# A change to a kernel

A Trainium2 kernel in Tile. Each change is traced through the code before it is run; then its result is given, and at the end why.

## The inputs

From the reference program:

~~~python
D_MODEL = 2048
BATCH = 1
SEQ = 256
DEPTH = 2
DEC_BATCH = 8
DEC_SEQ = 1
PAST_LEN = 2048
PAGE_SIZE = 128
N_META = 16
N_MIXERS = 2
N_POOL_LAYERS = (DEPTH + 1) // 2
N_RET_LAYERS = DEPTH // 2
POOL_WINDOWS = (2, 4, 8, 16)
POOL_GROUPS = len(POOL_WINDOWS)
POOL_GROUP_DIM = D_MODEL // POOL_GROUPS
POOL_BUF = max(POOL_WINDOWS) - 1
RET_HEADS = 8
RET_DK = D_MODEL // RET_HEADS
RET_DV = 2 * RET_DK
RET_VDIM = RET_HEADS * RET_DV
RET_IN = 2 * D_MODEL + 2 * RET_VDIM
RET_CHUNK = 128
ROPE_BASE = 10000.0
D_FF = 4 * D_MODEL
EPS = 1e-6
kernel_name = "pool_retention_hybrid_step"
_drawn_inputs = setup_inputs
def setup_inputs(seed: int = 0) -> dict:
    key = jax.random.key(seed)
    ks = jax.random.split(key, 16)
    f32 = jnp.float32
    nrm = lambda k, shp, sc: jax.random.normal(k, shp, f32) * sc
    return {
        "x_prompt": nrm(ks[0], (BATCH, SEQ, D_MODEL), 1.0),
        "x_sample": nrm(ks[1], (DEC_BATCH, DEC_SEQ, D_MODEL), 1.0),
        "state_pool": nrm(ks[2], (N_POOL_LAYERS, DEC_BATCH, POOL_BUF, D_MODEL), 1.0),
        "state_ret": nrm(ks[3], (N_RET_LAYERS, DEC_BATCH, RET_HEADS, RET_DK, RET_DV), 0.5),
        "meta_tokens": nrm(ks[4], (N_META, D_MODEL), 1.0),
        "pool_norm": 1.0 + nrm(ks[5], (N_POOL_LAYERS, D_MODEL), 0.02),
        "pool_w": nrm(ks[6], (N_POOL_LAYERS, POOL_GROUPS, POOL_GROUP_DIM, POOL_GROUP_DIM), POOL_GROUP_DIM ** -0.5),
        "pool_scale": 1.0 + nrm(ks[7], (N_POOL_LAYERS, D_MODEL), 0.02),
        "ret_norm": 1.0 + nrm(ks[8], (N_RET_LAYERS, D_MODEL), 0.02),
        "ret_w_in": nrm(ks[9], (N_RET_LAYERS, D_MODEL, RET_IN), D_MODEL ** -0.5),
        "ret_w_out": nrm(ks[10], (N_RET_LAYERS, RET_VDIM, D_MODEL), RET_VDIM ** -0.5),
        "mlp_norm": 1.0 + nrm(ks[11], (DEPTH, D_MODEL), 0.02),
        "mlp_w_up": nrm(ks[12], (DEPTH, D_MODEL, D_FF), D_MODEL ** -0.5),
        "mlp_w_down": nrm(ks[13], (DEPTH, D_FF, D_MODEL), D_FF ** -0.5),
        "final_norm": 1.0 + nrm(ks[14], (D_MODEL,), 0.02),
    }
def setup_inputs(seed=0):
    import zlib
    import numpy as np
    out = dict(_drawn_inputs(seed))
    spreads = {}
    factors = {'pool_norm': 2.749,
     'pool_scale': 3.403,
     'final_norm': 21.303,
     'mlp_norm': 8.0,
     'ret_w_out': 6.845}
    for name, (base, spread) in spreads.items():
        noise = np.random.default_rng([zlib.crc32(name.encode()), seed]).standard_normal(out[name].shape)
        drawn = base * np.exp(spread * noise) if base else spread * noise
        out[name] = __import__('jax').numpy.asarray(drawn.astype(out[name].dtype))
    for name, factor in factors.items():
        out[name] = (out[name] * factor).astype(out[name].dtype)
    return out
~~~

## The kernel

This version passes the check below.

~~~python
from contextlib import ExitStack
import numpy as np
import concourse.bass as bass
import concourse.tile as tile
from concourse import mybir
from concourse._compat import with_exitstack
from concourse.masks import make_identity
F32 = mybir.dt.float32
F32R = mybir.dt.float32r
AF = mybir.ActivationFunctionType
ALU = mybir.AluOpType
PSUM = bass.MemoryType.PSUM
P = 128
D = 2048
KT = D // P
NMETA = 16
NTOK = 272
NS = 8
C = NTOK + NS
CQ = C - NMETA
H = 8
DK = 256
DV = 512
FF = 8192
NBLK = FF // D
WINS = (2, 4, 8, 16)
EPS = 1e-6
LG = np.log1p(-np.exp2(-5.0 - np.arange(H, dtype=np.float32))).astype(np.float32).astype(np.float64)
GAMMA = [float(np.float32(np.exp(x))) for x in LG]
JT = ((0, 128, 0, 256), (128, 128, 112, 144), (256, 16, 240, 16))
DC = 416
RT = (128, 128, 96)
BC = 288
TB = 113
TC = 226
NC = 8 + NTOK - TC
RAWB = 3
YB = 2
WARM = 52
HALF = KT // 2
def tail_units(h):
    gs = [("g", h, i) for i in range(4)]
    os_ = [("o", h - 1, i) for i in range(4)] if h > 0 else []
    if h == H - 2:
        return gs
    if h == H - 1:
        return gs + [("o", h - 2, i) for i in range(4)] + os_
    return [x for i in range(4) for x in gs[i:i + 1] + os_[i:i + 1]]
def unit_order():
    order = [("pool", g, 0) for g in range(4)]
    def mlp(i):
        for b in range(NBLK):
            order.extend((f"up{i}", b * KT + n, 0) for n in range(KT))
            order.extend((f"down{i}", b, n) for n in range(KT))
    mlp(0)
    for h in range(H):
        for kind, cnt in (("v", 4), ("k", 2), ("q", 2)):
            order.extend((kind, h, i) for i in range(cnt))
        order.extend(tail_units(h))
    order.extend(("o", H - 1, i) for i in range(4))
    mlp(1)
    return order
ORDER = unit_order()
POOLED = frozenset(u for u, (k, h, _) in enumerate(ORDER)
                   if (k, h) in {("o", H - 2), ("o", H - 3)})
@with_exitstack
def trunk_step(ctx: ExitStack, tc: tile.TileContext, wst, xT_d, xtok_d, spool_d, xc_d, xs_d, gains_d, gB_d, band_d, cs_d,
               dec_d, kvec_d, sret_d, y_d, upt_d, ups_d, rp_d, rs_d):
    nc = tc.nc
    pers = ctx.enter_context(tc.tile_pool(name="pers", bufs=1))
    wraw = ctx.enter_context(tc.tile_pool(name="wraw", bufs=RAWB))
    wsp = ctx.enter_context(tc.tile_pool(name="wsp", bufs=4))
    tmp = ctx.enter_context(tc.tile_pool(name="tmp", bufs=2))
    pmm = ctx.enter_context(tc.tile_pool(name="pmm", bufs=4, space=PSUM))
    patt = ctx.enter_context(tc.tile_pool(name="patt", bufs=3, space=PSUM))
    pst = ctx.enter_context(tc.tile_pool(name="pst", bufs=1, space=PSUM))
    xT = pers.tile([P, KT, C], F32, name="xT")
    XH = [pers.tile([P, C], F32R, name=f"xh{k}") for k in range(KT)]
    XL = [pers.tile([P, C], F32R, name=f"xl{k}") for k in range(KT)]
    gains = pers.tile([P, 6, KT], F32, name="gains")
    ones = pers.tile([P, P], F32, name="ones")
    mean_d = pers.tile([P, 1], F32, name="mean_d")
    mean_v = pers.tile([P, 1], F32, name="mean_v")
    rstd = pers.tile([P, C], F32, name="rstd")
    ssq = pers.tile([P, C], F32, name="ssq")
    ident = pers.tile([P, P], F32, name="ident")
    e0 = pers.tile([P, 1], F32, name="e0")
    state = {"load": 0, "conv": 0, "mm": 0}
    raws, splits = {}, {}
    def load_unit():
        u = state["load"]
        if u >= len(ORDER):
            return
        state["load"] = u + 1
        t = wraw.tile([P, KT, P], F32, tag="raw", name=f"raw{u}")
        nc.sync.dma_start(out=t, in_=wst[u])
        raws[u] = t
    def conv_unit():
        u = state["conv"]
        if u >= len(ORDER):
            return
        state["conv"] = u + 1
        raw = raws.pop(u)
        parts = []
        for s in range(2):
            wh = wsp.tile([P, HALF, P], F32R, tag="wh", name=f"wh{u}_{s}")
            wl = wsp.tile([P, HALF, P], F32R, tag="wl", name=f"wl{u}_{s}")
            src = raw[:, s * HALF:(s + 1) * HALF, :]
            nc.scalar.copy(out=wh, in_=src)
            eng = nc.gpsimd if s == 1 and u in POOLED else nc.vector
            eng.tensor_tensor(out=wl, in0=src, in1=wh.bitcast(F32), op=ALU.subtract)
            parts.append((wh, wl))
        splits[u] = parts
        load_unit()
    def begin_unit(kind):
        u = state["mm"]
        assert ORDER[u][0] == kind, (ORDER[u], kind)
        state["mm"] = u + 1
        while state["conv"] < u + 2 and state["conv"] < len(ORDER):
            conv_unit()
        return splits.pop(u)
    def mm_acc(ps, parts, base, rhs_h, rhs_l, cols):
        n = len(rhs_h)
        for z, rhs in ((0, rhs_h), (1, rhs_h), (0, rhs_l)):
            for k in range(n):
                s, kk = divmod(base + k, HALF)
                nc.tensor.matmul(ps, parts[s][z][:, kk, :], rhs[k][:, cols], start=(rhs is rhs_h and z + k == 0),
                                 stop=(rhs is rhs_l and k == n - 1))
    def mm_tile(n):
        return pmm.tile([P, 512], F32, tag="mm", name="mm")[:, :n]
    def prep(n, gi, cols, split=True):
        w = cols.stop - cols.start
        x = xT[:, n, cols]
        g = gains[:, gi, n:n + 1]
        if split:
            nc.scalar.activation(out=XH[n][:, cols], in_=x, func=AF.Copy, scale=g)
        if n == 0:
            nc.scalar.activation(out=ssq[:, cols], in_=x, func=AF.Square)
        else:
            sq = tmp.tile([P, C], F32, tag="sq", name="sq")
            nc.scalar.activation(out=sq[:, :w], in_=x, func=AF.Square)
            if n < KT - 1:
                nc.gpsimd.tensor_tensor(out=ssq[:, cols], in0=ssq[:, cols], in1=sq[:, :w], op=ALU.add)
            else:
                state["sq"] = sq
        if split:
            nc.vector.scalar_tensor_tensor(out=XL[n][:, cols], in0=x, scalar=g, in1=XH[n][:, cols].bitcast(F32),
                                           op0=ALU.mult, op1=ALU.subtract)
        else:
            nc.scalar.activation(out=x, in_=x, func=AF.Copy, scale=g)
    def rsqrt(a, s):
        r, t, o = s
        nc.scalar.activation(out=r, in_=a, func=AF.Sqrt)
        nc.vector.reciprocal(r, r)
        nc.vector.tensor_tensor(out=t, in0=r, in1=r, op=ALU.mult)
        nc.vector.tensor_tensor(out=t, in0=t, in1=a, op=ALU.mult)
        nc.vector.scalar_tensor_tensor(out=t, in0=t, scalar=-3.0, in1=r, op0=ALU.add, op1=ALU.mult)
        nc.vector.tensor_scalar_mul(o, t, -0.5)
    def token_rstd(parts, w, mean):
        nj = 4 if w == C else 3
        nt = w // nj
        ps = pst.tile([P, 512], F32, tag="st", name="st")
        for j in range(nj):
            for i, a in enumerate(parts):
                nc.tensor.matmul(ps[:nt, j:j + 1], a[:, j * nt:(j + 1) * nt], mean, start=(i == 0),
                                 stop=(i == len(parts) - 1))
        s = tmp.tile([P, 4, 4], F32, tag="rs", name="rs")
        a, r, t, o = [s[:nt, i, :nj] for i in range(4)]
        nc.vector.tensor_scalar_add(a, ps[:nt, :nj], EPS)
        rsqrt(a, (r, t, o))
        dg = tmp.tile([P, C], F32, tag="dg", name="dg", bufs=1)
        dg3 = dg[:nt, :w].rearrange("p (j t) -> p j t", j=nj)
        nc.vector.tensor_tensor(out=dg3, in0=ident[:nt, :nt].unsqueeze(1).to_broadcast([nt, nj, nt]),
                                in1=o.unsqueeze(2).to_broadcast([nt, nj, nt]), op=ALU.mult)
        return dg[:nt, :w]
    def spread(dg, w):
        ps = pst.tile([P, 512], F32, tag="st", name="sp")[:, :w]
        nc.tensor.matmul(ps, ones[:dg.shape[0]], dg, start=True, stop=True)
        return ps
    def residual_rstd(cols):
        w = cols.stop - cols.start
        return token_rstd([ssq[:, cols], state["sq"][:, :w]], w, mean_d)
    def set_rstd(dg, cols):
        nc.scalar.copy(out=rstd[:, cols], in_=spread(dg, cols.stop - cols.start))
    ALL = slice(0, C)
    QC = slice(NMETA, C)
    with tc.tile_pool(name="pp", bufs=1) as pp, tc.tile_pool(name="pd", bufs=1) as pd:
        hw = D // 2
        xTf = xT.rearrange("p a b -> p (a b)")
        junk, junk2 = xTf[:, 0:hw], xTf[:, hw:D]
        NR = NC + 7 * NS
        xa, xb, xc, u2 = [pp.tile([P, D], F32, name=n) for n in ("xa", "xb", "xc", "u2")]
        xs = pp.tile([P, DV], F32, name="xs")
        band = pp.tile([P, 4, BC], F32, name="band")
        for dst, src in ((xc[:NC], xc_d[:NC]), (xa, xtok_d[0:P]), (xb, xtok_d[TB:TB + P]), (band, band_d), (u2[:NC], gB_d),
                         (xc[NC:NR], xc_d[NC:]), (xs[8:], xs_d), (gains, gains_d)):
            nc.sync.dma_start(out=dst, in_=src)
        load_unit()
        nc.vector.memset(ones, 1.0)
        nc.vector.memset(mean_d, 1.0 / D)
        nc.vector.memset(mean_v, 1.0 / DV)
        make_identity(nc, ident)
        nc.vector.memset(e0, 0.0)
        nc.vector.memset(e0[0:1, :], 1.0)
        warm = patt.tile([P, 512], F32, tag="att", name="warm")
        for _ in range(WARM):
            nc.tensor.matmul(warm[:, :P], ones, ones, start=True, stop=True)
        st = pp.tile([P, 3, 6], F32, name="st")
        nc.scalar.activation(out=st[:, 0, 5:6], in_=ones[:, 0:1], func=AF.Sqrt)
        for j, (x, r, c0, c1) in enumerate(((xc, NC, 241, 272), (xa, P, 0, 128), (xb, P, 128, 241))):
            s = st[:r, j]
            x = x[:r]
            nc.scalar.activation(out=junk[:r], in_=x[:, :hw], func=AF.Square, accum_out=s[:, 0:1])
            nc.vector.tensor_tensor_reduce(out=junk2[:r], in0=x[:, hw:], in1=x[:, hw:], op0=ALU.mult, op1=ALU.add,
                                           scale=1.0, scalar=0.0, accum_out=s[:, 1:2])
            nc.vector.tensor_tensor(out=s[:, 0:1], in0=s[:, 0:1], in1=s[:, 1:2], op=ALU.add)
            nc.vector.tensor_scalar(out=s[:, 1:2], in0=s[:, 0:1], scalar1=1.0 / D, scalar2=EPS, op0=ALU.mult,
                                    op1=ALU.add)
            rsqrt(s[:, 1:2], [s[:, i:i + 1] for i in (2, 3, 4)])
            nc.vector.tensor_scalar_mul(band[:r, :, c0:c1], band[:r, :, c0:c1], s[:, 4:5])
            if j == 2:
                for q in range(4):
                    qs = slice(q * DV, (q + 1) * DV)
                    nc.vector.scalar_tensor_tensor(out=xc[:NS, qs], in0=u2[:NS, qs], scalar=st[:NS, 0, 4:5],
                                                   in1=xc[:NS, qs], op0=ALU.mult, op1=ALU.mult)
                nc.vector.tensor_copy(xs[:NS], xc[:NS, D - DV:])
                nc.gpsimd.tensor_tensor(out=u2[:NC], in0=u2[:NC], in1=xc[:NC], op=ALU.mult)
                nc.gpsimd.tensor_scalar(out=u2[:NC], in0=u2[:NC], scalar1=st[:NC, 0, 4:5], scalar2=None, op0=ALU.mult)
        for q in range(4):
            nc.sync.dma_start(out=xT[:, 4 * q:4 * q + 4], in_=xT_d[:, 4 * q:4 * q + 4])
        for _ in range(RAWB - 1):
            load_unit()
        conv_unit()
        conv_unit()
        DH = pd.tile([P, KT, C], F32R, name="DH")
        DL = pd.tile([P, KT, C], F32R, name="DL")
        dh, dl = [[t[:, f, :] for f in range(KT)] for t in (DH, DL)]
        for f in range(KT):
            w = f // 4
            fs = slice(f * P, (f + 1) * P)
            ps = patt.tile([P, 512], F32, tag="att", name="dps")[:, :C]
            nc.tensor.matmul(ps[:, 0:128], xa[:, fs], band[:, w, 0:128], start=True, stop=True)
            nc.tensor.matmul(ps[:, 128:241], xb[:, fs], band[:, w, 128:241], start=True, stop=True)
            if w < 3:
                nc.tensor.matmul(ps[:, 241:280], xc[:NR, fs], band[:NR, w, 241:280], start=True, stop=True)
            else:
                nc.tensor.matmul(ps[:, 241:272], xc[:NC, fs], band[:NC, w, 241:272], start=True, stop=True)
                nc.tensor.matmul(ps[:, 272:280], xs[:, (f - 12) * P:(f - 11) * P], band[:, w, 280:288], start=True,
                                 stop=True)
            g = gains[:, 0, f:f + 1]
            pp_, ps_ = slice(0, NTOK), slice(NTOK, C)
            nc.scalar.activation(out=dh[f][:, pp_], in_=ps[:, pp_], func=AF.Copy, scale=g)
            nc.scalar.copy(out=dh[f][:, ps_], in_=ps[:, ps_])
            nc.vector.scalar_tensor_tensor(out=dl[f][:, pp_], in0=ps[:, pp_], scalar=g,
                                           in1=dh[f][:, pp_].bitcast(F32), op0=ALU.mult, op1=ALU.subtract)
            nc.vector.tensor_tensor(out=dl[f][:, ps_], in0=ps[:, ps_], in1=dh[f][:, ps_].bitcast(F32),
                                    op=ALU.subtract)
        for g in range(4):
            parts = begin_unit("pool")
            for i in range(4):
                n = g * 4 + i
                ps = mm_tile(C)
                mm_acc(ps, parts, i * 4, dh[g * 4:g * 4 + 4], dl[g * 4:g * 4 + 4], ALL)
                nc.vector.scalar_tensor_tensor(out=xT[:, n, :], in0=ps, scalar=gains[:, 1, n:n + 1], in1=xT[:, n, :],
                                               op0=ALU.mult, op1=ALU.add)
                prep(n, 3, ALL)
        nc.sync.dma_start(out=ups_d[:, 14], in_=xc[:NS])
        nc.gpsimd.dma_start(out=upt_d, in_=u2[NC - 15:NC])
    def mlp(i, cols, next_gi, split):
        T = cols.stop - cols.start
        with tc.tile_pool(name=f"mlp{i}", bufs=1) as mp:
            HH = [mp.tile([P, C], F32R, name=f"hh{i}_{k}") for k in range(KT)]
            HL = [mp.tile([P, C], F32R, name=f"hl{i}_{k}") for k in range(KT)]
            tc0 = slice(0, T)
            todo = []
            def up_out(ps, n):
                r = mp.tile([P, C], F32, tag="r", name="r", bufs=2)
                nc.vector.scalar_tensor_tensor(out=r[:, :T], in0=ps, scalar=0.0, in1=rstd[:, cols], op0=ALU.max,
                                               op1=ALU.mult)
                nc.scalar.activation(out=HH[n][:, :T], in_=r[:, :T], func=AF.Square)
                hf = mp.tile([P, C], F32, tag="hf", name="hf", bufs=2)
                nc.gpsimd.tensor_tensor(out=hf[:, :T], in0=r[:, :T], in1=r[:, :T], op=ALU.mult)
                nc.vector.tensor_tensor(out=HL[n][:, :T], in0=hf[:, :T], in1=HH[n][:, :T].bitcast(F32),
                                        op=ALU.subtract)
            for b in range(NBLK):
                for n in range(KT):
                    parts = begin_unit(f"up{i}")
                    first = b == 0 and n < 3
                    if i == 0 and b == 1 and n == 0:
                        tc.keep_in_program_order(nc.sync.dma_start(out=ups_d[:, 0:14], in_=spool_d[:, 1:15]))
                    ps = patt.tile([P, 512], F32, tag="att", name="mm0")[:, :T] if first else mm_tile(T)
                    mm_acc(ps, parts, 0, XH, XL, cols)
                    todo.append((ps, n))
                    if b == 0 and n == 1:
                        dg = residual_rstd(cols)
                    if b == 0 and n < 2:
                        continue
                    if b == 0 and n == 2:
                        set_rstd(dg, cols)
                    for t in todo:
                        up_out(*t)
                    todo.clear()
                for n in range(KT):
                    parts = begin_unit(f"down{i}")
                    ps = mm_tile(T)
                    mm_acc(ps, parts, 0, HH, HL, tc0)
                    nc.vector.tensor_tensor(out=xT[:, n, cols], in0=ps, in1=xT[:, n, cols], op=ALU.add)
                    if b == NBLK - 1:
                        prep(n, next_gi, cols, split)
    mlp(0, ALL, 2, True)
    with tc.tile_pool(name="rp", bufs=1) as rp, tc.tile_pool(name="rs", bufs=3) as rsp:
        cs = rp.tile([P, 2, C], F32, name="cs")
        nc.sync.dma_start(out=cs, in_=cs_d)
        kvec = rp.tile([P, H, 3], F32, name="kvec")
        nc.sync.dma_start(out=kvec, in_=kvec_d)
        mean_m = rp.tile([P, P], F32, name="mean_m")
        nc.vector.memset(mean_m, 1.0 / DV)
        spaced = rp.tile([P, 4, P], F32, name="spaced")
        nc.gpsimd.memset(spaced, 0.0)
        rtok = rp.tile([P, 3], F32, name="rtok")
        cos, sin = cs[:, 0], cs[:, 1]
        def tail_copies(src, n):
            t = rp.tile([P, 4, 6, 16], F32, tag="tail", name="tail")[:, :n]
            nc.scalar.copy(out=t, in_=src[:, :, JT[2][0]:NTOK].unsqueeze(2).to_broadcast([P, n, 6, 16]))
            return t.rearrange("p n r t -> p n (r t)")
        def token_cols(src, n):
            tail = tail_copies(src, n)
            return lambda i, j: src[:, i, JT[j][0]:JT[j][0] + P] if j < 2 else tail[:, i]
        def start_tables(dg):
            set_rstd(dg, ALL)
            nc.vector.tensor_tensor(out=cs, in0=cs, in1=rstd.unsqueeze(1).to_broadcast([P, 2, C]), op=ALU.mult)
            rps = pst.tile([P, 512], F32, tag="st", name="rtp")
            cols = token_cols(rstd.unsqueeze(1), 1)
            for j in range(3):
                nc.tensor.matmul(rps[:RT[j], j:j + 1], cols(0, j), e0, start=True, stop=True)
                nc.vector.tensor_copy(rtok[:RT[j], j:j + 1], rps[:RT[j], j:j + 1])
        YH, YL = {}, {}
        cur = {}
        gates = {}
        def v_unit(h, i):
            parts = begin_unit("v")
            ps = mm_tile(C)
            mm_acc(ps, parts, 0, XH, XL, ALL)
            if i == 0:
                cur["v"] = rp.tile([P, 4, C], F32, tag="vT", name=f"vT{h}")
            nc.scalar.copy(out=cur["v"][:, i, :], in_=ps)
            if h == 0 and i == 1:
                cur["dg"] = residual_rstd(ALL)
            if h == 0 and i == 2:
                start_tables(cur["dg"])
        def rope_unit(h, kind, i, cols):
            parts = begin_unit(kind)
            w = cols.stop - cols.start
            ps = mm_tile(w)
            mm_acc(ps, parts, 0, XH, XL, cols)
            if i == 1:
                b = rp.tile([P, 2, C], F32, tag="rpb", name="rpb")
            else:
                cur[kind] = rp.tile([P, 2, C], F32, tag=kind + "T", name=f"{kind}T{h}")
            t = cur[kind] if i == 0 else b
            nc.vector.tensor_tensor(out=t[:, 0, :w], in0=ps, in1=(sin if i else cos)[:, cols], op=ALU.mult)
            nc.vector.tensor_tensor(out=t[:, 1, :w], in0=ps, in1=(cos if i else sin)[:, cols], op=ALU.mult)
            if i == 1:
                t = cur[kind]
                nc.gpsimd.tensor_tensor(out=t[:, 0, :w], in0=t[:, 0, :w], in1=b[:, 0, :w], op=ALU.subtract)
                nc.gpsimd.tensor_tensor(out=t[:, 1, :w], in0=t[:, 1, :w], in1=b[:, 1, :w], op=ALU.add)
        def g_unit(h, i):
            parts = begin_unit("g")
            ps = mm_tile(CQ)
            mm_acc(ps, parts, 0, XH, XL, QC)
            if i == 0:
                gates[h] = rp.tile([P, 4, CQ], F32, tag="gs", name=f"gs{h}")
            gr = gates[h][:, i, :]
            nc.vector.tensor_tensor(out=gr, in0=ps, in1=rstd[:, QC], op=ALU.mult)
            nc.scalar.activation(out=gr, in_=gr, func=AF.Silu)
        def o_unit(h, m, last):
            parts = begin_unit("o")
            for i in range(4):
                n = 4 * m + i
                ps = mm_tile(CQ)
                mm_acc(ps, parts, 4 * i, [YH[h][:, k, :] for k in range(4)], [YL[h][:, k, :] for k in range(4)],
                       slice(0, CQ))
                nc.vector.tensor_tensor(out=xT[:, n, QC], in0=ps, in1=xT[:, n, QC], op=ALU.add)
                if last:
                    prep(n, 4, QC)
        def att_ps():
            return patt.tile([P, 512], F32, tag="att", name="att")
        def v_tokens(h, j):
            vT = cur["v"]
            if j == 0:
                cur["vs"] = vs = rp.tile([P, 4, NS], F32, tag="vs", name="vs")
                nc.vector.tensor_tensor(out=vs, in0=vT[:, :, NTOK:], op=ALU.mult,
                                        in1=rstd[:, NTOK:].unsqueeze(1).to_broadcast([P, 4, NS]))
                cur["vtok"] = [rp.tile([P, n, DV], dt, tag=t, name=f"{t}{h}")
                               for t, n, dt in (("vh", 3, F32R), ("vl", 2, F32R), ("vc", 3, F32))]
                cur["acc"] = rp.tile([P, 6], F32, tag="acc", name="acc")
                cur["vcols"] = token_cols(vT, 4)
            vh, vl, vc = cur["vtok"]
            acc = cur["acc"]
            nt, nr = JT[j][1], RT[j]
            rt = rtok[:nr, j:j + 1]
            ps = att_ps()
            for i in range(4):
                nc.tensor.transpose(ps[:nr, i * P:(i + 1) * P], cur["vcols"](i, j), ident)
            nc.scalar.activation(out=vc[:nt, j], in_=ps[:nt], func=AF.Copy, scale=rt[:nt], accum_out=acc[:nt, j:j + 1])
            split(vh[:, j], vl[:, min(j, 1)], ps, nr, rt, 64)
            nc.vector.tensor_scalar_mul(acc[:nt, 3 + j:4 + j], acc[:nt, j:j + 1], -1.0 / DV)
            nc.scalar.activation(out=vc[:nt, j], in_=vc[:nt, j], func=AF.Identity, bias=acc[:nt, 3 + j:4 + j])
        def split(hi, lo, ps, nr, scale, r0):
            rows = slice(0, nr)
            nc.scalar.activation(out=hi[rows], in_=ps[rows], func=AF.Copy, scale=scale)
            if nr < P:
                rows, lo = slice(r0, r0 + 32), hi
            nc.vector.scalar_tensor_tensor(out=lo[rows], in0=ps[rows], scalar=scale[rows],
                                           in1=hi[rows].bitcast(F32), op0=ALU.mult, op1=ALU.subtract)
        def attention(h, last):
            qT, kT, vs, (vh, vl, vc) = cur["q"], cur["k"], cur["vs"], cur["vtok"]
            dec = rp.tile([P, DC], F32, tag="dec", name=f"dec{h}")
            nc.sync.dma_start(out=dec, in_=dec_d[h])
            sts = {}
            def load_state(b):
                t = rsp.tile([P, 4, DK], F32, tag="sret", name=f"s{h}_{b}")
                tc.keep_in_program_order(nc.sync.dma_start(out=t, in_=sret_d[h, b]))
                sts[b] = t
            for b in range(3):
                load_state(b)
            rows = []
            def sample_rows(g):
                nc.vector.tensor_copy(spaced[:, 0:2, 0:P:32], qT[:, :, CQ - NS + 4 * g:CQ - NS + 4 * g + 4])
                nc.vector.tensor_scalar_mul(spaced[:, 2:4, 0:P:32], kT[:, :, NTOK + 4 * g:NTOK + 4 * g + 4], 1.0 / 16)
                ps = att_ps()
                for i in range(4):
                    nc.tensor.transpose(ps[:, i * P:(i + 1) * P], spaced[:, i], ident)
                r = rp.tile([P, 2 * DK], F32, tag="rows", name="rows")
                nc.scalar.copy(out=r, in_=ps)
                rows.append(r)
            sample_rows(0)
            kdh, kdl = [rp.tile([P, n, DK], F32R, tag=f"kd{n}", name=f"kd{n}_{h}") for n in (3, 2)]
            cols = token_cols(kT, 2)
            for j in range(3):
                if j != 1:
                    ps = att_ps()
                off = DK if j == 1 else 0
                for i in range(2):
                    nc.tensor.transpose(ps[:RT[j], off + i * P:off + (i + 1) * P], cols(i, j), ident)
                split(kdh[:, j], kdl[:, min(j, 1)], ps[:, off:off + DK], RT[j], kvec[:RT[j], h, j:j + 1], 32)
            yield True
            ps = att_ps()
            pr = rp.tile([P, DC], F32, tag="pr", name="pr")
            off = 0
            for j, (t0, nt, q0, nq) in enumerate(JT):
                for i in range(2):
                    nc.tensor.matmul(ps[:nt, off:off + nq], kT[:, i, t0:t0 + nt], qT[:, i, q0:q0 + nq], start=(i == 0),
                                     stop=(i == 1))
                off += nq
            nc.vector.tensor_tensor(out=pr[:, 0:400], in0=ps[:, 0:400], in1=dec[:, 0:400], op=ALU.mult)
            nc.vector.tensor_tensor(out=pr[:16, 400:416], in0=ps[:16, 400:416], in1=dec[:16, 400:416], op=ALU.mult)
            OC = rp.tile([P, 4, CQ], F32, tag="oc", name=f"oc{h}")
            OS = rp.tile([P, 4, NS], F32, tag="os", name="os")
            def sample(b):
                if b + 3 < NS:
                    load_state(b + 3)
                bc = rp.tile([P, 2 * DK], F32, tag="bc", name="bc", bufs=2)
                nc.gpsimd.partition_broadcast(bc, rows[b // 4][32 * (b % 4):32 * (b % 4) + 1, :])
                s = sts[b]
                for z in range(2):
                    kv = rp.tile([P, 2, DK], F32, tag="kv", name="kv", bufs=2)
                    for i in range(2):
                        nc.scalar.activation(out=kv[:, i, :], in_=bc[:, 256:512], func=AF.Copy,
                                             scale=vs[:, 2 * z + i, b:b + 1])
                    nc.vector.scalar_tensor_tensor(out=s[:, 2 * z:2 * z + 2], in0=s[:, 2 * z:2 * z + 2],
                                                   scalar=GAMMA[h], in1=kv, op0=ALU.mult, op1=ALU.add)
                for i in range(4):
                    nc.vector.tensor_tensor_reduce(out=bc[:, 256:512], in0=s[:, i, :], in1=bc[:, 0:256], op0=ALU.mult,
                                                   op1=ALU.add, scale=1.0, scalar=0.0, accum_out=OS[:, i, b:b + 1])
                nc.sync.dma_start(out=rs_d[h, b], in_=s)
            def prompt_o(half):
                ps = att_ps()
                for q in range(2):
                    i = half * 2 + q
                    off = 0
                    for j, (_, nt, q0, nq) in enumerate(JT):
                        nc.tensor.matmul(ps[:, q * 256 + q0:q * 256 + q0 + nq], vc[:nt, j, i * P:(i + 1) * P],
                                         pr[:nt, off:off + nq], start=(j == 0), stop=(j == 2))
                        off += nq
                nc.scalar.copy(out=OC[:, half * 2:half * 2 + 2, 0:256], in_=ps.rearrange("p (a b) -> p a b", a=2))
            def prompt_state(i):
                ps = att_ps()
                ds_ = slice(i * P, (i + 1) * P)
                for j in range(2):
                    for m, (a, b) in enumerate(((kdh, vh), (kdl, vh), (kdh, vl))):
                        nc.tensor.matmul(ps, a[:, j, ds_], b[:, j], start=(j + m == 0), stop=False)
                nc.tensor.matmul(ps, kdh[:96, 2, ds_], vh[:96, 2], start=False, stop=True)
                so = rp.tile([P, DV], F32, tag="so", name="so")
                nc.scalar.copy(out=so, in_=ps)
                nc.sync.dma_start(out=rp_d[h, i], in_=so)
            if last:
                work = {2: (prompt_o, 0), 3: (prompt_o, 1)}
            else:
                work = {1: (prompt_o, 0), 2: (prompt_o, 1), 3: (prompt_state, 0), 4: (prompt_state, 1)}
            for b in range(NS):
                sample(b)
                if b == 3:
                    sample_rows(1)
                if b in work:
                    f, a = work[b]
                    f(a)
                yield not (last and b == 0)
            ps = pst.tile([P, 512], F32, tag="st", name="om")
            om = rp.tile([P, NS], F32, tag="om", name="om")
            nc.vector.tensor_reduce(out=om, in_=OS.rearrange("p v b -> p b v"), op=ALU.add, axis=mybir.AxisListType.X)
            nc.tensor.matmul(ps[:, :NS], mean_m, om, start=True, stop=True)
            nc.vector.tensor_tensor(out=OC[:, :, 256:CQ], in0=OS, op=ALU.subtract,
                                    in1=ps[:, :NS].unsqueeze(1).to_broadcast([P, 4, NS]))
            if last:
                prompt_state(0)
            sq = rp.tile([P, 4, CQ], F32, tag="yh", name="osq", bufs=YB)
            nc.scalar.activation(out=sq, in_=OC, func=AF.Square)
            nc.gpsimd.tensor_tensor(out=sq[:, 0:2], in0=sq[:, 0:2], in1=sq[:, 2:4], op=ALU.add)
            nc.gpsimd.tensor_tensor(out=sq[:, 0], in0=sq[:, 0], in1=sq[:, 1], op=ALU.add)
            yield True
            if last:
                prompt_state(1)
            dg = token_rstd([sq[:, 0]], CQ, mean_v)
            yield True
            ro = rp.tile([P, CQ], F32, tag="ro", name="ro")
            nc.scalar.copy(out=ro, in_=spread(dg, CQ))
            YH[h] = rp.tile([P, 4, CQ], F32R, tag="yh", name=f"yh{h}", bufs=YB)
            YL[h] = rp.tile([P, 4, CQ], F32R, tag="yl", name=f"yl{h}", bufs=YB)
            for i in range(4):
                nc.gpsimd.tensor_tensor(out=OC[:, i], in0=OC[:, i], in1=gates[h][:, i], op=ALU.mult)
            for i in range(4):
                eng = nc.vector if last and i % 2 == 0 else nc.gpsimd
                eng.tensor_tensor(out=OC[:, i], in0=OC[:, i], in1=ro, op=ALU.mult)
                nc.scalar.copy(out=YH[h][:, i], in_=OC[:, i])
                nc.vector.tensor_tensor(out=YL[h][:, i], in0=OC[:, i], in1=YH[h][:, i].bitcast(F32), op=ALU.subtract)
            yield True
        att = [None]
        def advance(flush=False):
            while att[0] is not None:
                try:
                    if next(att[0]) and not flush:
                        return
                except StopIteration:
                    att[0] = None
        for h in range(H):
            for i in range(4):
                v_unit(h, i)
                advance()
            for i in range(2):
                rope_unit(h, "k", i, ALL)
                for j in ((0, 1), (2,))[i]:
                    v_tokens(h, j)
                advance()
            for i in range(2):
                rope_unit(h, "q", i, QC)
                advance()
            advance(True)
            att[0] = attention(h, h == H - 1)
            for kind, hh, i in tail_units(h):
                if kind == "g":
                    g_unit(hh, i)
                else:
                    o_unit(hh, i, False)
                advance()
        advance(True)
        for i in range(4):
            o_unit(H - 1, i, True)
    mlp(1, QC, 5, False)
    rps = spread(residual_rstd(QC), CQ)
    nc.scalar.copy(out=rstd[:, QC], in_=rps)
    for n in range(KT):
        x = xT[:, n, QC]
        if n % 3 == 2:
            nc.gpsimd.tensor_tensor(out=x, in0=x, in1=rstd[:, QC], op=ALU.mult)
        else:
            nc.vector.tensor_tensor(out=x, in0=rps if n < 4 else rstd[:, QC], in1=x, op=ALU.mult)
        if n in (1, 4, 8, 12, 15):
            n0 = {1: 0, 4: 2, 8: 5, 12: 9, 15: 13}[n]
            nc.sync.dma_start(out=y_d[:, n0:n + 1], in_=xT[:, n0:n + 1, QC])
def constants():
    band = np.zeros((P, 4, BC), np.float64)
    for wi, w in enumerate(WINS):
        full = np.zeros((C, C))
        for t in range(NTOK):
            full[max(0, t - w + 1):t + 1, t] = 1.0 / min(w, t + 1)
            full[t, t] -= 1.0
        band[:, wi, 0:128] = full[0:P, 0:128]
        band[:, wi, 128:241] = full[TB:TB + P, 128:241]
        band[8:NC, wi, 241:272] = full[TC:NTOK, 241:272]
        for b in range(NS):
            if w < 16:
                band[b, wi, 272 + b] = 1.0 / w - 1.0
                band[NC + b * 7 + 8 - w:NC + b * 7 + 7, wi, 272 + b] = 1.0 / w
            else:
                band[b, wi, 280 + b] = 1.0 / w - 1.0
                band[8 + b * 15:8 + b * 15 + 15, wi, 280 + b] = 1.0 / w
    pos = np.concatenate([np.arange(NTOK), np.full(NS, 2048)]).astype(np.float32)
    inv = (np.float32(10000.0) ** (-np.arange(P, dtype=np.float32) / np.float32(P))).astype(np.float32)
    ang = (pos[None, :] * inv[:, None]).astype(np.float64)
    cs = np.stack([np.cos(ang), np.sin(ang)], axis=1)
    dec = np.zeros((H, P, DC))
    kvec = np.zeros((P, H, 3))
    for h in range(H):
        off = 0
        for j, (t0, nt, q0, nq) in enumerate(JT):
            i = np.arange(q0, q0 + nq) + NMETA
            d = i[None, :] - (t0 + np.arange(nt))[:, None]
            dec[h, :nt, off:off + nq] = np.where(d >= 0, np.exp(np.maximum(d, 0) * LG[h]), 0.0) / 16.0
            kd = np.exp((NTOK - 1 - t0 - np.arange(nt)) * LG[h]) / 16.0
            kvec[:RT[j], h, j] = kd if j < 2 else np.tile(kd / 2.0, 6)
            off += nq
    return [a.astype(np.float32) for a in (band, cs, dec, kvec)]
def weight_stream(pool_w, w_in, w_out, w_up, w_down):
    def ktile(w):
        return w.reshape(-1, P, P).transpose(1, 0, 2)
    def ntile(w):
        return w.reshape(4, P, 4, P).transpose(1, 2, 0, 3).reshape(P, KT, P)
    base = {"q": 0, "k": D, "v": 2 * D, "g": 4 * D}
    width = {"q": DK, "k": DK, "v": DV, "g": DV}
    out = np.empty((len(ORDER), P, KT, P), np.float32)
    for u, (kind, a, b) in enumerate(ORDER):
        if kind == "pool":
            out[u] = ntile(pool_w[a])
        elif kind == "o":
            out[u] = ntile(w_out[a * DV:(a + 1) * DV, b * DV:(b + 1) * DV])
        elif kind in base:
            c0 = base[kind] + a * width[kind] + b * P
            out[u] = ktile(w_in[:, c0:c0 + P])
        elif kind[:-1] == "up":
            out[u] = ktile(w_up[int(kind[-1])][:, a * P:(a + 1) * P])
        else:
            out[u] = ktile(w_down[int(kind[-1])][a * D:(a + 1) * D, b * P:(b + 1) * P])
    return out
def kernel(**inputs):
    import concourse.bacc as _bacc
    from concourse.bass_utils import run_bass_kernel_spmd as _run
    inp = {k: np.asarray(v) for k, v in inputs.items()}
    def cols(v):
        return v.reshape(KT, P).T
    xcat = np.concatenate([inp["meta_tokens"], inp["x_prompt"][0], inp["x_sample"][:, 0]], axis=0)
    gains = np.stack([cols(v) for v in (inp["pool_norm"][0], inp["pool_scale"][0], inp["ret_norm"][0],
                                        inp["mlp_norm"][0], inp["mlp_norm"][1], inp["final_norm"])], axis=1)
    spool = inp["state_pool"][0]
    band, cs, dec, kvec = constants()
    sret = inp["state_ret"][0].reshape(NS, H, DK, 4, P).transpose(1, 0, 4, 3, 2)
    arrays = {
        "wst": weight_stream(inp["pool_w"][0], inp["ret_w_in"][0], inp["ret_w_out"][0], inp["mlp_w_up"],
                             inp["mlp_w_down"]),
        "xT": xcat.T.reshape(KT, P, C).transpose(1, 0, 2),
        "xtok": xcat,
        "spool": spool,
        "xc": np.concatenate([xcat[NTOK:], xcat[TC:NTOK], spool[:, 8:].reshape(NS * 7, D)], axis=0),
        "xs": spool[:, :, D - DV:].reshape(NS * 15, DV),
        "gains": gains,
        "gB": np.broadcast_to(inp["pool_norm"][0], (NC, D)),
        "band": band, "cs": cs, "dec": dec, "kvec": kvec,
        "sret": sret,
    }
    arrays = {k: np.ascontiguousarray(v) for k, v in arrays.items()}
    outs = {"y": (P, KT, CQ), "upt": (15, D), "ups": (NS, 15, D), "rp": (H, 2, P, DV), "rs": (H, NS, P, 4, DK)}
    nc = _bacc.Bacc("TRN2", target_bir_lowering=False, num_devices=1)
    args = [nc.dram_tensor("in_" + k, a.shape, F32, kind="ExternalInput").ap() for k, a in arrays.items()]
    args += [nc.dram_tensor("out_" + k, s, F32, kind="ExternalOutput").ap() for k, s in outs.items()]
    with tile.TileContext(nc, schedule_with_timeline_sim=True) as tc:
        trunk_step(tc, *args)
    r = _run(nc, [{"in_" + k: a for k, a in arrays.items()}], core_ids=[0]).results[0]
    r = {k: np.asarray(r["out_" + k]) for k in outs}
    y = np.ascontiguousarray(r["y"].transpose(2, 1, 0).reshape(CQ, D))
    rs = np.ascontiguousarray(r["rs"].transpose(1, 0, 4, 3, 2).reshape(1, NS, H, DK, DV))
    return (y[None, :256], y[256:].reshape(NS, 1, D), r["upt"][None, None], r["ups"][None],
            r["rp"].reshape(1, 1, H, DK, DV), rs)
~~~

## The check

Each version is built for the chip and then run in the instruction-level simulator with its race detector on. The run must end, and the outputs must be finite and agree with the reference within bounds. A version can fail by a data race, a semaphore race, a deadlock, NaN or inf, wrong values, a read of memory that it has not written, or a refusal by the build. The simulator fills memory that was never written with NaN and refuses most reads of bytes that still belong to an earlier tile. Tile gives a tile its slot at its first write; tiles of one tag take their slots in the order in which the code first writes them, while other ready work may be reordered; a deadlock over slots is found when the kernel is built.

## Change 1, to the kernel above

~~~diff
--- before.py
+++ after.py
@@ -308,15 +308,14 @@
                     if b == NBLK - 1:
                         prep(n, next_gi, cols, split)
     mlp(0, ALL, 2, True)
-    with tc.tile_pool(name="rp", bufs=1) as rp, tc.tile_pool(name="rs", bufs=3) as rsp:
+    with tc.tile_pool(name="rp", bufs=1) as rp, tc.tile_pool(name="rs", bufs=3) as rsp, \
+            tc.tile_pool(name="rd", bufs=2, space=bass.MemoryType.DRAM) as rdp:
         cs = rp.tile([P, 2, C], F32, name="cs")
         nc.sync.dma_start(out=cs, in_=cs_d)
         kvec = rp.tile([P, H, 3], F32, name="kvec")
         nc.sync.dma_start(out=kvec, in_=kvec_d)
         mean_m = rp.tile([P, P], F32, name="mean_m")
         nc.vector.memset(mean_m, 1.0 / DV)
-        spaced = rp.tile([P, 4, P], F32, name="spaced")
-        nc.gpsimd.memset(spaced, 0.0)
         rtok = rp.tile([P, 3], F32, name="rtok")
         cos, sin = cs[:, 0], cs[:, 1]
         def tail_copies(src, n):
@@ -417,24 +416,26 @@
             qT, kT, vs, (vh, vl, vc) = cur["q"], cur["k"], cur["vs"], cur["vtok"]
             dec = rp.tile([P, DC], F32, tag="dec", name=f"dec{h}")
             nc.sync.dma_start(out=dec, in_=dec_d[h])
-            sts = {}
+            rd = rdp.tile([NS, 2, 2, P], F32, tag="rd", name=f"rd{h}")
+            ps = att_ps()
+            nc.tensor.matmul(ps[:2 * NS, 0:P], qT[:, :, CQ - NS:CQ], ident, start=True, stop=True)
+            nc.tensor.matmul(ps[:2 * NS, P:2 * P], kT[:, :, NTOK:C], ident, start=True, stop=True)
+            rows = rp.tile([2 * NS, 2, P], F32, tag="rows", name="rows")
+            nc.scalar.copy(out=rows[:, 0], in_=ps[:2 * NS, 0:P])
+            nc.scalar.activation(out=rows[:, 1], in_=ps[:2 * NS, P:2 * P], func=AF.Copy, scale=1.0 / 16)
+            for i in range(2):
+                tc.keep_in_program_order(nc.sync.dma_start(out=rd[:, :, i], in_=rows[i * NS:(i + 1) * NS]))
+            sts, bcs = {}, {}
             def load_state(b):
                 t = rsp.tile([P, 4, DK], F32, tag="sret", name=f"s{h}_{b}")
                 tc.keep_in_program_order(nc.sync.dma_start(out=t, in_=sret_d[h, b]))
                 sts[b] = t
+                t = rsp.tile([P, 2 * DK], F32, tag="bc", name=f"bc{h}_{b}")
+                row = rd[b:b + 1].rearrange("b t i f -> b (t i f)")
+                tc.keep_in_program_order(nc.sync.dma_start(out=t, in_=row.to_broadcast([P, 2 * DK])))
+                bcs[b] = t
             for b in range(3):
                 load_state(b)
-            rows = []
-            def sample_rows(g):
-                nc.vector.tensor_copy(spaced[:, 0:2, 0:P:32], qT[:, :, CQ - NS + 4 * g:CQ - NS + 4 * g + 4])
-                nc.vector.tensor_scalar_mul(spaced[:, 2:4, 0:P:32], kT[:, :, NTOK + 4 * g:NTOK + 4 * g + 4], 1.0 / 16)
-                ps = att_ps()
-                for i in range(4):
-                    nc.tensor.transpose(ps[:, i * P:(i + 1) * P], spaced[:, i], ident)
-                r = rp.tile([P, 2 * DK], F32, tag="rows", name="rows")
-                nc.scalar.copy(out=r, in_=ps)
-                rows.append(r)
-            sample_rows(0)
             kdh, kdl = [rp.tile([P, n, DK], F32R, tag=f"kd{n}", name=f"kd{n}_{h}") for n in (3, 2)]
             cols = token_cols(kT, 2)
             for j in range(3):
@@ -460,9 +461,7 @@
             def sample(b):
                 if b + 3 < NS:
                     load_state(b + 3)
-                bc = rp.tile([P, 2 * DK], F32, tag="bc", name="bc", bufs=2)
-                nc.gpsimd.partition_broadcast(bc, rows[b // 4][32 * (b % 4):32 * (b % 4) + 1, :])
-                s = sts[b]
+                s, bc = sts[b], bcs[b]
                 for z in range(2):
                     kv = rp.tile([P, 2, DK], F32, tag="kv", name="kv", bufs=2)
                     for i in range(2):
@@ -500,8 +499,6 @@
                 work = {1: (prompt_o, 0), 2: (prompt_o, 1), 3: (prompt_state, 0), 4: (prompt_state, 1)}
             for b in range(NS):
                 sample(b)
-                if b == 3:
-                    sample_rows(1)
                 if b in work:
                     f, a = work[b]
                     f(a)
~~~

### Trace

1. Hunks in order.
   - Pools: adds DRAM pool `rdp` (bufs=2). Removes `spaced` and its memset.
   - Head of `attention`: adds DRAM tile `rd` [8,2,2,128], two matmuls into one `att` bank, `rows` [16,2,128] (tag `rows`, bufs=1), and two DMAs into `rd`. `load_state` also fills a `bc` tile (now in `rsp`, bufs=3) by a broadcast DMA. `sample_rows` goes.
   - `sample`: drops `partition_broadcast`, takes `bcs[b]`.
   - Sample loop: drops `sample_rows(1)`.

2. Space. `spaced` was 4·128·4 = 2048 B per partition and is gone. `rows` goes from 2048 to 1024 B. `bc` goes from 2·2048 in `rp` to 3·2048 in `rsp`. Net: −2048 −1024 +2048 = −1024 B. PSUM tags do not change, and `rd` is in DRAM. Space closes.

3. The matmuls. `nc.tensor.matmul(ps[:2 * NS, 0:P], qT[:, :, CQ - NS:CQ], ident, ...)`. The Trainium skill's TensorE page gives `lhsT.T @ rhs`. The stationary is [128, 2, 8], so 16 columns in order (i, b); the moving operand is the 128×128 identity. Output row 8i+b, column f holds q[f, i, b]. Output is 16 partitions from 0 and 128 fp32 = 512 B, within a bank. The second matmul writes columns 128..255 from `kT[:, :, NTOK:C]`, columns 272..279.
   Is a stationary with two free dims legal? Its partition dim steps one row and the later dims step 280 and 1 elements along the partition, which is what an operand encoding expresses. Both operands are fp32, like `ones` and `dg` in `spread`. No printed line states a 2-D limit; a builder check on this shape stays a small residual doubt.

4. Does the second `start=True` destroy the first result? On the PSUM page it clears has_written bits over the bank, not data, and each group here is a single matmul with its stop set. Nothing accumulates later, so columns 0..127 survive. The two ScalarE reads come after these writes, and Tile orders pairs of engines on one bank.

5. Are the sources written? `qT` is [P,2,C] filled to `:w` with w = CQ = 264; columns 256..263 are inside it. `kT` is filled to 280. Both halves of the rope are finished in program order by the GpSimd subtract and add before `attention(h)` is first advanced, and Tile makes PE wait for them. The old code read the same columns in two groups of four.

6. Rows. `rows[:, 0]` gets q and `rows[:, 1]` gets k/16 through `scale=1.0 / 16`, the factor the removed `tensor_scalar_mul` had. All 16·256 elements are written by ScalarE at start partition 0. The DMA reads `rows[8:16]`, starting at partition 8; a DMA is not tied to compute quadrants, and dim 0 alone steps partitions.

7. Layout through DRAM. `rd[:, :, i]` has shape [8,2,128], indexed (b, t, f), equal to `rows[8i:8i+8]`, also (b, t, f). For i=0 it writes rd[b,t,0,:]; for i=1, rd[b,t,1,:]. The two are disjoint and together cover all 8·512 elements. The read `"b t i f -> b (t i f)"` for b=0 gives offset 0: q half 0, q half 1, k half 0, k half 1, 128 each. So `bc[:, 0:256]` is q and `bc[:, 256:512]` is k/16. The old `rows` had transposes 0,1 of q at columns 0..255 and 2,3 of k at 256..511. For b=4 the row is rd[4], where the old code used group 1, row 0; for b=7, rd[7] against group 1, row 96. Same values.

8. The broadcast: `row` is [1,512] and `to_broadcast([P, 2 * DK])` steps 0 over partitions on the source. The DMA page lets a source repeat; the destination names each element once. Its outer dim on the destination is 128.

9. Is the DRAM write-to-read ordered? The DMA page warns that two DMAs on one queue are not ordered, so `keep_in_program_order` alone would not do. But `rd` is a pool tile, and Tile records reads and writes of its tiles and puts semaphore waits between them; each broadcast overlaps both writes in `rd`. `rows` of head h+1 waits for the two DMAs that read the previous one.

10. Slots of `bc`. Trips: `load_state(0..2)` fills slots 0,1,2. At sample 0, `load_state(3)` comes before sample 0's reads in code. Does bc3 overwrite bc0? Its slot is bc0's, whose release depends on all accessors, the four `tensor_tensor_reduce` included, which are traced after it. The `sret` tag already behaves so: s3 needs s0's slot, freed after `rs_d[h, 0]` is stored. At sample 4 `load_state(7)` takes bc4's slot; samples 5..7 load nothing. At the next head tile 0 follows bc7, eight tiles per head, 64 in all.

11. Is there a cycle among the ordered DMAs? In code the marked DMAs of a head come in the order rd0, rd1, s0, bc0, s1, bc1, s2, bc2, s3, bc3 and so on. s3 waits for the store of s0, which needs bc0, earlier in that order. bc3 waits for sample 0's reads, also behind earlier entries only. The store `rs_d` is not marked, and already comes after the marked s3 in code in the passing version, so marking evidently does not hold unmarked stores behind s3. rd of head h+1 follows s7 and bc7 of head h, and needs `rows`, ScalarE and PE work of `attention` of head h+1, whose code begins after the flush. No edge runs back.

12. Removed work and its waits. The GpSimd broadcast was what filled `bc`; now the DMA does, and ScalarE's `kv` and the VectorE reduces wait for that. The reduce's `out=bc[:, 256:512]` overwrites k after both `kv` passes read it, ordered as a write after reads on the same tile. `spaced`, `rows[b // 4]` and `sample_rows` have no remaining use. The early `ps` is a separate `att` tile; bufs=3 rotates as before, one tile replacing one at that point and one fewer later.

13. Weighing. Values, layout, slots and chain all close. The riskiest new access is the broadcast read of `rd` after its two DMA writes, closed by `rd` coming from `rdp.tile(...)`, so that Tile tracks it. What remains is a possible build refusal of the 3-D stationary or the DRAM tile view, which no printed line shows. The forecast is a pass.

Verdict before the run: it passes the check (chance of passing: 80 in 100).

### Result

The version was refused by the build.

~~~text
AssertionError: matmul: the stationary operand (lhsT) lowers to [[560, 128], [280, 2], [1, 8]], which must be a [K, M] pattern with exactly one free dimension (got 3 dims including the partition dim); slice or rearrange lhsT so its free dims merge (the compiler back end: "RHS AP can only have one free dimension")
  line 663, in kernel: trunk_step(tc, *args)
  line 562, in trunk_step: advance()
  line 539, in advance: if next(att[0]) and not flush:
  line 421, in attention: nc.tensor.matmul(ps[:2 * NS, 0:P], qT[:, :, CQ - NS:CQ], ident, start=True, stop=True)
~~~

## Trying a fix

The message names the stationary of the first new matmul: `qT[:, :, CQ - NS:CQ]` lowers to 128 partitions with step 560 (2 · 280), then two free dims, [280, 2] for the halves and [1, 8] for the samples. A half ends 272 elements before the next slice begins, so the dims cannot merge, and the builder takes exactly one free dim. Step 3 met this as a residual doubt and let it through. `kT[:, :, NTOK:C]` in the next matmul has the same shape and the same fault. A repair can give each matmul one half, a [128, 8] stationary of step 1. Placing the second half at PSUM partition 8 would leave the 32-partition grid, so the four results go side by side in columns, on partitions 0..7. `rows` and `rd` then hold one 512-element row per sample, and one DMA stores them.

~~~diff
--- before.py
+++ after.py
@@ -417,13 +417,13 @@
             dec = rp.tile([P, DC], F32, tag="dec", name=f"dec{h}")
             nc.sync.dma_start(out=dec, in_=dec_d[h])
-            rd = rdp.tile([NS, 2, 2, P], F32, tag="rd", name=f"rd{h}")
+            rd = rdp.tile([NS, 2 * DK], F32, tag="rd", name=f"rd{h}")
             ps = att_ps()
-            nc.tensor.matmul(ps[:2 * NS, 0:P], qT[:, :, CQ - NS:CQ], ident, start=True, stop=True)
-            nc.tensor.matmul(ps[:2 * NS, P:2 * P], kT[:, :, NTOK:C], ident, start=True, stop=True)
-            rows = rp.tile([2 * NS, 2, P], F32, tag="rows", name="rows")
-            nc.scalar.copy(out=rows[:, 0], in_=ps[:2 * NS, 0:P])
-            nc.scalar.activation(out=rows[:, 1], in_=ps[:2 * NS, P:2 * P], func=AF.Copy, scale=1.0 / 16)
             for i in range(2):
-                tc.keep_in_program_order(nc.sync.dma_start(out=rd[:, :, i], in_=rows[i * NS:(i + 1) * NS]))
+                nc.tensor.matmul(ps[:NS, i * P:(i + 1) * P], qT[:, i, CQ - NS:CQ], ident, start=True, stop=True)
+                nc.tensor.matmul(ps[:NS, DK + i * P:DK + (i + 1) * P], kT[:, i, NTOK:C], ident, start=True, stop=True)
+            rows = rp.tile([NS, 2 * DK], F32, tag="rows", name="rows")
+            nc.scalar.copy(out=rows[:, 0:DK], in_=ps[:NS, 0:DK])
+            nc.scalar.activation(out=rows[:, DK:2 * DK], in_=ps[:NS, DK:2 * DK], func=AF.Copy, scale=1.0 / 16)
+            tc.keep_in_program_order(nc.sync.dma_start(out=rd, in_=rows))
             sts, bcs = {}, {}
             def load_state(b):
@@ -432,5 +432,5 @@
                 sts[b] = t
                 t = rsp.tile([P, 2 * DK], F32, tag="bc", name=f"bc{h}_{b}")
-                row = rd[b:b + 1].rearrange("b t i f -> b (t i f)")
+                row = rd[b:b + 1, :]
                 tc.keep_in_program_order(nc.sync.dma_start(out=t, in_=row.to_broadcast([P, 2 * DK])))
                 bcs[b] = t
~~~

Each stationary now has the single free dim [1, 8]. The four outputs fill 512 fp32 columns, one bank, in the order q0, q1, k0, k1 that `bc` needs. `rows` grows from 1024 to 2048 B, so the total only returns to that of the passing kernel. What may have been hidden is a refusal of the DRAM tile or its broadcast, or a slot cycle through the marked `bc` loads; the code shows no such cycle, so a pass is likelier. Chance of passing: 80 in 100.

The patched version passed the check.

The run confirms that one half per stationary clears the build, and that the four column blocks, the DRAM tile `rd` and its broadcast pass the check; the patched version was not run on a chip. The patch cures the fault for the check and keeps the change's route. It gives up the 1024 B that the change saved and issues four matmuls for two. No other printed stationary needs mending.

## Why change 1 failed

Without a DoubleRow `perf_mode`, as here, a matmul's stationary operand may have only one free dimension once its mergeable dims are merged. The rule comes from the build's message. Before the change, `sample_rows` copied the columns into `spaced` and handed `nc.tensor.transpose` one `spaced[:, i]` at a time, so no two-dimensional column slice reached the TensorE. The `kT` slice was not reached, because the build stopped at the first matmul.

On a chip. The build refuses this version, so no program exists and nothing reaches a chip.

The trace in hindsight. Step 3 went wrong. It wrote out the operand's two later dims and accepted them as "what an operand encoding expresses", since "No printed line states a 2-D limit". A general operand encoding was taken to settle what matmul accepts as its stationary. The printed kernel pointed the other way: every other stationary leaves one free dim, as `parts[s][z][:, kk, :]`, `kT[:, i, t0:t0 + nt]`, `a[:, j * nt:(j + 1) * nt]` and `kdh[:, j, ds_]` show. That was suggestive; the limit itself is stated only by the message.

Step 13 named "a possible build refusal of the 3-D stationary" and still forecast a pass. Of its other doubt, the DRAM tile and its broadcast were accepted in the patched version; the view `"b t i f -> b (t i f)"` was replaced there by `rd[b:b + 1, :]`, so no run tested it.

To carry over. When a change slices two or more free dims of a tile for a matmul's stationary operand, write out its step and count pairs and check that they merge into a single free dim; a middle index of more than one entry left whole over a contiguous slice of several, but not all, columns does not merge.
